# A change to a kernel

A Trainium2 kernel in Tile for eight cores. Each change is traced through the code before it is run; then its result is given, and at the end why.

## The inputs

From the reference program:

~~~python
D_MODEL = 1024
BATCH = 1
SEQ = 512
DEPTH = 2
CTX_LEN = 256
GRID_W = 64
ROPE_THETA = 10000.0
RMS_EPS = 1e-6
QBLK = 128
NEG_INF = -1e30
N_BRANCH = 3
MLA_HEADS = 8
MLA_NOPE = 64
MLA_ROPE = 32
MLA_V = 64
MLA_Q_RANK = 384
MLA_KV_RANK = 256
MLA_WIDTH = MLA_HEADS * MLA_V
MLA_SCALE = (MLA_NOPE + MLA_ROPE) ** -0.5
SWA_HEADS = 8
SWA_KV_HEADS = 2
SWA_GROUP = SWA_HEADS // SWA_KV_HEADS
SWA_HEAD_DIM = 64
SWA_WIDTH = SWA_HEADS * SWA_HEAD_DIM
SWA_KV_WIDTH = SWA_KV_HEADS * SWA_HEAD_DIM
WINDOW = 128
SWA_BAND = QBLK + 2 * WINDOW
SWA_SCALE = SWA_HEAD_DIM ** -0.5
AX_HEADS = 8
AX_KV_HEADS = 2
AX_GROUP = AX_HEADS // AX_KV_HEADS
AX_HEAD_DIM = 64
AX_WIDTH = AX_HEADS * AX_HEAD_DIM
AX_KV_WIDTH = AX_KV_HEADS * AX_HEAD_DIM
AX_SCALE = AX_HEAD_DIM ** -0.5
KV_SPLITS = (MLA_KV_RANK, MLA_ROPE, SWA_KV_WIDTH, SWA_KV_WIDTH, AX_KV_WIDTH, AX_KV_WIDTH)
Q_SPLITS = (MLA_Q_RANK, SWA_WIDTH, AX_WIDTH, MLA_WIDTH, SWA_WIDTH, AX_WIDTH, N_BRANCH * D_MODEL)
def setup_float32(seed: int = 0) -> dict:
    key = jax.random.key(0)
    ks = jax.random.split(key, 20)
    D = D_MODEL
    f32 = jnp.float32
    def nrm(k, shape, scale):
        return jax.random.normal(k, shape, f32) * scale
    return {
        'x': nrm(ks[0], (BATCH, SEQ, D), 1.0),
        'c': nrm(ks[1], (BATCH, D), 1.0),
        'ctx': nrm(ks[2], (BATCH, CTX_LEN, D), 1.0),
        'c_ctx': nrm(ks[3], (D,), 1.0),
        'ada_w': nrm(ks[4], (DEPTH, D, 3 * D), 0.5 * D ** -0.5),
        'ada_b': nrm(ks[5], (DEPTH, 3 * D), 0.02),
        'norm_w': 1.0 + nrm(ks[6], (DEPTH, D), 0.1),
        'w_in': nrm(ks[7], (DEPTH, D, IN_WIDTH), D ** -0.5),
        'mla_q_norm': 1.0 + nrm(ks[8], (DEPTH, MLA_Q_RANK), 0.1),
        'mla_w_uq': nrm(ks[9], (DEPTH, MLA_Q_RANK, MLA_HEADS * (MLA_NOPE + MLA_ROPE)), MLA_Q_RANK ** -0.5),
        'mla_kv_norm': 1.0 + nrm(ks[10], (DEPTH, MLA_KV_RANK), 0.1),
        'mla_w_ukv': nrm(ks[11], (DEPTH, MLA_KV_RANK, MLA_HEADS * (MLA_NOPE + MLA_V)), MLA_KV_RANK ** -0.5),
        'swa_sink': nrm(ks[12], (DEPTH, SWA_HEADS), 0.5),
        'ax_q_norm': 1.0 + nrm(ks[13], (DEPTH, AX_HEAD_DIM), 0.1),
        'ax_k_norm': 1.0 + nrm(ks[14], (DEPTH, AX_HEAD_DIM), 0.1),
        'w_o_mla': nrm(ks[15], (DEPTH, MLA_WIDTH, D), MLA_WIDTH ** -0.5),
        'w_o_swa': nrm(ks[16], (DEPTH, SWA_WIDTH, D), SWA_WIDTH ** -0.5),
        'w_o_ax': nrm(ks[17], (DEPTH, AX_WIDTH, D), AX_WIDTH ** -0.5),
        'w_out': nrm(ks[18], (DEPTH, D, D), D ** -0.5),
        'final_norm_w': 1.0 + nrm(ks[19], (D,), 0.1),
    }
def setup_float32(seed=0):
    import zlib
    import numpy as np
    out = dict(_drawn_inputs(seed))
    spreads = {}
    factors = {'ctx': 4.329,
     'ada_b': 7.68,
     'norm_w': 6.974,
     'mla_q_norm': 8.0,
     'mla_w_uq': 4.461,
     'mla_kv_norm': 8.0,
     'swa_sink': 8.0,
     'ax_q_norm': 8.0,
     'ax_k_norm': 8.0}
    for name, (base, spread) in spreads.items():
        noise = np.random.default_rng([zlib.crc32(name.encode()), seed]).standard_normal(out[name].shape)
        drawn = base * np.exp(spread * noise) if base else spread * noise
        out[name] = jnp.asarray(drawn.astype(out[name].dtype))
    for name, factor in factors.items():
        out[name] = (out[name] * factor).astype(out[name].dtype)
    return out
def setup_inputs():
    return {k: jnp.asarray(v).astype(jnp.bfloat16) for k, v in setup_float32(0).items()}
~~~

## The kernel

This version passes the check below. Parts that the changes do not touch are left out, as marked.

~~~python
import numpy as np
from concourse import mybir
import concourse.bass as bass
F32 = mybir.dt.float32
F16 = mybir.dt.float16
BF = mybir.dt.bfloat16
F32R = mybir.dt.float32r
AF = mybir.ActivationFunctionType
OP = mybir.AluOpType
AX = mybir.AxisListType
RG = [list(range(8))]
EPS = 1e-6
# ... lines 13 to 15 left out
def _rope_cols(t, valid):
    row, col = t // 64, t % 64
# ... lines 18 to 46 left out
def kernel(tc, ins, outs):
    nc = tc.nc
    V, S, P, G = nc.vector, nc.scalar, nc.tensor, nc.gpsimd
# ... lines 50 to 52 left out
    qt_d = nc.inline_tensor(qt_np, name="rope_q")
# ... lines 54 to 58 left out
    with es:
        sb = es.enter_context(tc.sbuf_pool(name="sb", bufs=1))
        tmp = es.enter_context(tc.sbuf_pool(name="tmp", bufs=2))
        ppA = es.enter_context(tc.psum_pool(name="ppA", bufs=2))
        ppZ = es.enter_context(tc.psum_pool(name="ppZ", bufs=2))
        ppB = es.enter_context(tc.psum_pool(name="ppB", bufs=2))
        def psA(shape=(128, 512), dt=F32):
            return ppA.tile(list(shape), dt, tag="a", name="pa")
        def psZ(shape, dt=F32):
            return ppZ.tile(list(shape), dt, tag="z", name="pz")
        def psB(shape=(128, 2, 512), dt=F32):
            return ppB.tile(list(shape), dt, tag="b", name="pb")
        def mm(out, lhsT, rhs, start, stop):
            P.matmul(out, lhsT, rhs, start=start, stop=stop, skip_group_check=True)
        def dma(out, in_):
            nc.sync.dma_start(out=out, in_=in_)
# ... lines 75 to 97 left out
        dma(vec[48:64], ins["norm_w"].rearrange("l (j p) -> (l j) p", p=128))
        W = {}
        def gate(dst, src):
            V.tensor_copy(dst, src)
        def load_tok(l, ks, g=None):
            if ks[0] == 0:
                W["tok"] = sb.tile([128, 8, 1184], BF, name="wtok", tag="wtok")
            wv = ins["w_in"][l].rearrange("(k p) c -> p k c", p=128)
            for k in ks:
                if g is not None:
                    gate(W["tok"][0:1, k, 0:1], g)
                dma(W["tok"][:, k:k + 2, :], wv[:, k:k + 2, 0:1184])
        def load_cols(l, key, width, parts, g=None):
            if key not in W or W[key][0] != l:
                W[key] = (l, sb.tile([128, 8, width], BF, name="w" + key))
            t = W[key][1]
            wv = ins["w_in"][l].rearrange("(k p) c -> p k c", p=128)
            for o, c0, wd in parts:
                if g is not None:
                    gate(t[0:1, 0, o:o + 1], g)
                dma(t[:, :, o:o + wd], wv[:, :, bass.ds(pid * wd + c0, wd)])
        QP = ((0, 1184, 64), (64, 1696, 64))
        ZP = ((128, 2208, 64), (192, 2720, 64), (256, 3232, 64))
        GP = ((0, 3744, 128), (128, 4768, 128), (256, 5792, 128))
        def load_small(l):
            W["uq"] = sb.tile([128, 3, 96], BF, name="wuq")
            dma(W["uq"][:], ins["mla_w_uq"][l].rearrange("(k p) c -> p k c", p=128)[:, :, bass.ds(pid * 96, 96)])
            W["ukv"] = sb.tile([128, 2, 128], BF, name="wukv")
            dma(W["ukv"][:], ins["mla_w_ukv"][l].rearrange("(k p) c -> p k c", p=128)[:, :, bass.ds(pid * 128, 128)])
            W["sink"] = sb.tile([128, 1], BF, name="wsink")
            dma(W["sink"][:], ins["swa_sink"][l:l + 1, bass.ds(pid, 1)].partition_broadcast(128).rearrange("p o c -> p (o c)"))
        def load_norms(l):
            W["na"] = sb.tile([128, 128], BF, name="wna")
            dma(W["na"][:, 0:64], ins["ax_q_norm"][l:l + 1, :].partition_broadcast(128).rearrange("p o c -> p (o c)"))
            dma(W["na"][:, 64:128], ins["ax_k_norm"][l:l + 1, :].partition_broadcast(128).rearrange("p o c -> p (o c)"))
            W["nc"] = sb.tile([96, 640], BF, name="wnc")
            dma(W["nc"][:, 0:384], ins["mla_q_norm"][l:l + 1, :].partition_broadcast(96).rearrange("p o c -> p (o c)"))
# ... lines 135 to 142 stand in the diff
            W["out"] = sb.tile([128, 8, 1024], BF, name="wout", tag="wout")
            wv = ins["w_out"][l].rearrange("(k p) c -> p k c", p=128)
            for k in range(0, 8, 4):
                dma(W["out"][:, k:k + 4, :], wv[:, k:k + 4, :])
        load_tok(0, (0,))
        qtab = sb.tile([128, 4, 192], F32, name="qtab")
        eps = sb.tile([128, 1], F32, name="eps")
        G.memset(eps[:], EPS)
        ones_r = sb.tile([128, 128], F32R, name="ones_r")
        G.memset(ones_r[:].bitcast(F32), 1.0)
        vx = {}
        for b in "msa":
            vx[b] = sb.tile([128, 6, 65], F16, name="vx" + b)
            G.memset(vx[b][:, :, 64:65], 2.0)
        kB = {}
        for b, kk in (("m", 96), ("s", 64), ("a", 64)):
            kB[b] = sb.tile([kk + 1, 8, 96], F16, name="kBx" + b)
            G.memset(kB[b][kk:kk + 1], 1.0)
        dumm = sb.tile([128, 1], F32, name="dumm")
        def warm(n):
            pw = psZ((128, 384))
            for _ in range(n):
                mm(pw[:], identb, cb[:], True, True)
        def table(fn, src):
            S.activation(dumm[0:src.shape[0]], src, fn, scale=0.0, bias=eps[0:src.shape[0]])
        pv = psA((128, 16), BF)
# ... lines 169 to 172 left out
        S.activation(th[:], vc[:], AF.Tanh, scale=0.5)
        table(AF.Sqrt, th[:, 0:1])
        sc2 = tmp.tile([128, 16], F32, name="sc2")
        V.scalar_tensor_tensor(sc2[:], th[:], 1.0, vc[:], OP.add, OP.mult)
# ... lines 177 to 182 left out
        def mods(l):
            pm = psA((128, 3, 4))
            for i in range(3):
                for k in range(8):
                    mm(pm[:, i, :], ada[l][:, k, 128 * i:128 * i + 128], cs[:, k, :], k == 0, k == 7)
# ... lines 188 to 190 left out
            V.tensor_tensor(msrc[:], pm[:, :, 0:2], mlo[:], OP.add)
            mall = sb.tile([128, 8, 6], F32, name=f"mall{l}")
            return msrc, (mall[:], msrc[:].rearrange("p a b -> p (a b)"), "repeat", "R p f -> S p R f", {})
        def mods_end(l, item):
            mv = item[0].rearrange("p r (i g) -> p (r i) g", g=2)
            bias = vt[:, 24 * l:24 + 24 * l]
            nw = vt[:, 48 + 8 * l:56 + 8 * l]
            M = sb.tile([128, 24, 2], F32, name=f"M{l}")
            V.tensor_tensor(M[:], mv, bias.unsqueeze(2).to_broadcast([128, 24, 2]), OP.add)
            V.scalar_tensor_tensor(M[:, 8:16, :], M[:, 8:16, :], 1.0, nw.unsqueeze(2).to_broadcast([128, 8, 2]), OP.add, OP.mult)
# ... lines 201 to 205 left out
        def xchg(*groups):
            outs_ = [it[0] for g in groups for it in g]
            with tc.collective(replica_groups=RG, shared_outs=outs_, sems=len(groups)) as cc:
                incs = []
                for sem, items in zip(cc.sems, groups):
                    incs.append(0)
                    for dst, src, kind, pat, sizes in items:
                        incs[-1] += cc.remote_dma_broadcast_einops(dst, src, remote_sem=sem, sizes=sizes, **{kind: pat})
                for sem, inc, items in zip(cc.sems, incs, groups):
                    cc.wait_inc(sem, inc, acquire=[it[0] for it in items])
        M = [None, None]
        msrc, mit = mods(0)
        load_tok(0, (2, 4, 6), msrc[0:1, 0, 0:1])
        dma(id16[:], i16_d[:, :])
        rown = sb.tile([96, 192], F32, name="rown")
# ... lines 221 to 228 stand in the diff
            px = psA((128, 4, 96), BF)
            for j in range(4):
                P.transpose(px[:, j, :], xs[:, 512 * hf + 128 * j:512 * hf + 128 * j + 128], identb[0:96, 0:96])
            xt_ = sb.tile([128, 4, 96], F32, name=f"xT0{hf}", tag=f"xT0{hf}")
            V.tensor_copy(xt_[:].rearrange("d j (p q) -> d j q p", q=6), px[:].rearrange("d j (q p) -> d j q p", q=6))
            xT0.append(xt_)
        pv2 = psA((128, 64), BF)
# ... lines 236 to 241 left out
        rqm = qtab[:, :, 128:192]
        def swp(ap):
            return ap.rearrange("p (a s d) -> p a s d", a=2, s=2)
        def tables(l):
            na = W["na"]
# ... lines 247 to 250 left out
            V.tensor_tensor(kc[:, 2, :], rown[:, 0:64], wk, OP.mult)
            for s in range(2):
                V.tensor_tensor(swp(ks_[:, 2, :])[:, :, s], swp(rown[:, 64:128])[:, :, s], swp(wk)[:, :, 1 - s], OP.mult)
            V.tensor_copy(kc[:, 3, :], kc[:, 2, :])
            V.tensor_copy(ks_[:, 3, :], ks_[:, 2, :])
        def qtables(l):
            wq = W["na"][:, 0:64]
            if l == 0:
                V.tensor_copy(cosq[:, 0:4, 0], qtab[:, :, 0:64])
                V.tensor_copy(sinq[:, :, 0], qtab[:, :, 64:128])
                G.memset(cosq[:, 4:6, 0], 1.0)
                V.tensor_copy(cosq[:, 4:6, 1], wq.unsqueeze(1).to_broadcast([128, 2, 64]))
            V.tensor_tensor(cosq[:, 0:4, 1], qtab[:, :, 0:64], wq.unsqueeze(1).to_broadcast([128, 4, 64]), OP.mult)
            for a in range(2):
                for s in range(2):
                    o0, i0 = 32 * a + 16 * s, 32 * a + 16 * (1 - s)
                    V.tensor_tensor(sinq[:, :, 1, o0:o0 + 16], qtab[:, :, 64 + o0:80 + o0],
                                    wq[:, i0:i0 + 16].unsqueeze(1).to_broadcast([128, 4, 16]), OP.mult)
# ... lines 269 to 274 left out
        wi = {"m": 0, "s": 1, "a": 2}
        def layer(l, xT):
            hl = l == 0
            nparts = 2 if hl else 1
            nT = 96 if l == 0 else 64
            nj = 6 if l == 0 else 4
            nq = 768 if l == 0 else 512
            jgroups = ((0, 4), (4, 2)) if nj == 6 else ((0, 4),)
            M_ = M[l]
            pr = psA((128, 96))
            for hf in range(2):
                sq = tmp.tile([128, 4, 96], F32R, name=f"sq{hf}", tag=f"t3b{hf}", bufs=1)
# ... lines 287 to 293 stand in the diff
            h = tmp.tile([128, 8, 96], F32, name="h", tag="t3a", bufs=1)
            hh = sb.tile([128, 8, 96], F16, name="hh")
            if hl:
                hlo = sb.tile([128, 8, 96], F16, name="hlo", tag="hlo")
            def q4(t, hf):
# ... lines 299 to 304 left out
            for hf in range(2):
                if hl:
                    V.tensor_tensor(q4(h, hf), xT[hf][:], rsb, OP.mult)
                else:
                    V.tensor_tensor(pq(q4(h, hf)), pq(xT[hf][:]), mb(8, hf), OP.mult)
            for hf in range(2):
                if hl:
                    V.tensor_tensor(pq(q4(h, hf)), pq(q4(h, hf)), mb(8, hf), OP.mult)
                    V.tensor_tensor(pq(q4(h, hf)), pq(q4(h, hf)), mb(0, hf), OP.add)
                    S.copy(q4(hh, hf), q4(h, hf))
                else:
                    V.tensor_tensor(q4(h, hf), q4(h, hf), rsb, OP.mult)
                    V.tensor_tensor(pq(q4(hh, hf)), pq(q4(h, hf)), mb(0, hf), OP.add)
            Hh = sb.tile([128, 8, 8, 96], F16, name="Hh")
            xi = [[(Hh[:], hh[:], "repeat", "R p k t -> S p k R t", {})]]
            if hl:
# ... lines 321 to 323 left out
            xchg(*xi)
            if hl:
                tables(0)
                load_cols(0, "qz", 320, ZP, hlo[0:1, 0, 0:1])
            wt = W["tok"]
# ... lines 329 to 356 left out
            kBs = sb.tile([64, 2, 8, 96], F16, name="kBs", tag="kBs")
# ... lines 358 to 362 left out
            def kchain(b, src):
# ... lines 364 to 368 left out
                for s in range(2):
                    V.tensor_tensor(Kt[:].rearrange("p g d -> p (g d)").rearrange(n4, s=2, d=16)[:, :, s],
                                    src.rearrange(n4, s=2, d=16)[:, :, 1 - s],
                                    ks_[:, 2 * bi:2 * bi + 2].rearrange("p g d -> p (g d)").rearrange(n4, s=2, d=16)[:, :, s], OP.mult)
                V.tensor_tensor(Kr[:], s3, kc[:, 2 * bi:2 * bi + 2], OP.mult)
                V.tensor_tensor(Kr[:], Kr[:], Kt[:], OP.add)
                if b == "a":
                    V.tensor_tensor(Kr[:], Kr[:], ss[:].unsqueeze(2).to_broadcast([96, 2, 64]), OP.mult)
                if hl:
# ... lines 378 to 384 left out
            def kcopy(b, K3):
                bi = "sa".index(b)
                if hl:
# ... lines 388 to 393 left out
                    S.copy(heads(kBs, bi), pk[0:64, 2:4].unsqueeze(2).to_broadcast([64, 2, 4, 96]))
                else:
# ... lines 396 to 399 left out
                    e1(heads(kBs, bi), pk[:].unsqueeze(2).to_broadcast([64, 2, 4, 96]))
            Ka = kchain("a", akp)
            for b, src in (("a", avp), ("s", svp)):
                vsrc[b] = sb.tile([96, 2, 4, 64], F16, name="v" + b)
                S.copy(vsrc[b][:], src.rearrange("p (g d) -> p g d", g=2).unsqueeze(2).to_broadcast([96, 2, 4, 64]))
            Ks = kchain("s", skp)
            kcopy("a", Ka)
# ... lines 407 to 414 stand in the diff
            pq_ = psB((128, 2, 4, 128))
            def qproj(Ht):
                for j in range(nj):
                    for k in range(8):
                        mm(pq_[:, j // 4, j % 4, :], tokj(Ht, j, k), wh[:, k, 0:128],
                           (k == 0) and Ht is Hh and j % 4 == 0, (k == 7) and (Ht is not Hh or not hl))
            qproj(Hh)
            if hl:
                qproj(Hl)
            q32 = tmp.tile([128, nj, 2, 64], F32, name="q32", tag="q32", bufs=1)
            for j0, n in jgroups:
                S.copy(q32[:, j0:j0 + n].rearrange("p j b d -> p j (b d)"), pq_[:, j0 // 4, 0:n])
            zt = sb.tile([128, 6, 192], F32, name="zt")
            tz = sb.tile([128, 6, 192], F16, name="tzz")
            def zproj(j):
                pz = psZ((128, 2, 192))
# ... lines 431 to 442 stand in the diff
                        fillq.pop(0)()
            def gunits(b, hf):
                st = {}
# ... lines 446 to 455 stand in the diff
                            S.activation(gsrc[:, 4 * hf:4 * hf + 4, b, :], src, AF.Tanh, scale=0.5)
                        else:
                            S.activation(gsrc[:, :, b, :], src, AF.Tanh, scale=0.5)
                return [lambda k0=k0: unit(k0) for k0 in (0, 2, 4, 6)]
            for b in (2, 1, 0):
                for hf in range(2 if nT == 96 else 1):
                    fillq += gunits(b, hf)
            KR = tmp.tile([96, 2, 32], F32, name="KR", bufs=1)
            for s in range(2):
                V.tensor_tensor(swp(KR[:, 1])[:, :, s], swp(kr)[:, :, 1 - s], swp(rown[:, 160:192])[:, :, s], OP.mult)
            V.tensor_tensor(KR[:, 0], kr, rown[:, 128:160], OP.mult)
            V.tensor_tensor(KR[:, 0], KR[:, 0], KR[:, 1], OP.add)
            KRh = tmp.tile([96, nparts, 32], F16, name="KRh", bufs=1)
# ... lines 469 to 474 stand in the diff
            S.activation(ssc[:, 0:1], ssc[:, 0:1], AF.Sqrt, scale=1.0 / 384, bias=eps[0:96])
            rsc = tmp.tile([96, 2], F32, name="rsc")
            V.reciprocal(rsc[:], ssc[:])
            cn = tmp.tile([96, 640], F32, name="cn", tag="t3c", bufs=1)
            V.scalar_tensor_tensor(cn[:, 384:640], ckv, rsc[:, 1:2], W["nc"][:, 384:640], OP.mult, OP.mult)
            V.scalar_tensor_tensor(cn[:, 0:384], cq, rsc[:, 0:1], W["nc"][:, 0:384], OP.mult, OP.mult)
            cn16 = tmp.tile([96, nparts, 640], F16, name="cn16", tag="t3d", bufs=1)
            S.copy(cn16[:, 0, :], cn[:])
# ... lines 483 to 493 stand in the diff
            krs = sb.tile([64, 96], F16, name="krs")
            S.copy(krs[0:32 * nparts, :], pkr[0:32 * nparts, :])
            C = sb.tile([128, nparts * 5, 8, 96], F16, name="C", tag="wout")
            kmh = sb.tile([96, 8, 96], F16, name="kmh")
            gr = {"a": [], "s": []}
            kA = {}
            for b in "as":
                bi = "sa".index(b)
                if hl:
                    kA[b] = sb.tile([128, 8, 96], F16, name="kA_" + b)
                    gr[b].append((kA[b][:], kAs[:, bi], "rearrange", A2A, {}))
                gr[b].append((kB[b][0:64], kBs[:, bi], "rearrange", A2A, {}))
            gv_ = [(vx[b][:, :, 0:64], vsrc[b][:].rearrange("p g s d -> p (g s) d"), "rearrange", A2AV, {"q": 6}) for b in "as"]
            g2 = [(C[:], csrc[:], "repeat", "R p k t -> S p k R t", {})]
            if hl:
                g2.append((kmh[64:96], krs[0:32], "repeat", "R p f -> S p R f", {}))
                g2.append((kB["m"][64:96], krs[32:64], "repeat", "R p f -> S p R f", {}))
# ... lines 511 to 520 stand in the diff
            V.tensor_reduce(qss[:], qsq[:], AX.X, OP.add)
            qrt = tmp.tile([128, nj], F32, name="qrt")
            S.activation(qrt[:], qss[:], AF.Sqrt, scale=1.0 / 64, bias=eps[:])
            table(AF.Tanh, qrt[:, 0:1])
            qrs = tmp.tile([128, nj], F32, name="qrs")
# ... lines 526 to 530 left out
            for s in range(2):
                V.tensor_tensor(tv[:, :, s, :], qv[:, :, 1 - s, :], sv4[:, :, s, :], OP.mult)
            V.tensor_tensor(q32[:].rearrange("p j b d -> p (j b d)"), q32[:].rearrange("p j b d -> p (j b d)"),
                            cosq[:, 0:nj].rearrange("p j b d -> p (j b d)"), OP.mult)
            V.tensor_tensor(qf, qf, qt[:], OP.add)
            V.reciprocal(qrs[:], qrt[:])
            V.tensor_tensor(q32[:, :, 1, :], q32[:, :, 1, :], qrs[:].unsqueeze(2).to_broadcast([128, nj, 64]), OP.mult)
            QS = tmp.tile([128, nj, 2, nparts, 64], F16, name="QS", bufs=1)
            qA, qB = {}, {}
            def qfin(b):
                bi = "sa".index(b)
                S.activation(QS[:, :, bi, 0, :], q32[:, :, bi], AF.Copy, scale=0.125)
                if hl:
                    V.scalar_tensor_tensor(QS[:, :, bi, 1, :], q32[:, :, bi], 0.125, QS[:, :, bi, 0, :], OP.mult, OP.subtract)
            def qtr(b):
                bi = "sa".index(b)
                if hl:
                    qA[b] = sb.tile([128, nq], F16, name="qA" + b)
                qB[b] = sb.tile([65, 768], F16, name="qB" + b)
                for j0, n in jgroups:
                    c0 = 128 * j0
                    pp = psA((64 * nparts, 128 * n), F16)
                    for jj in range(n):
                        P.transpose(pp[:, 128 * jj:128 * jj + 128], QS[:, j0 + jj, bi].rearrange("p h d -> p (h d)"), id16[:, :])
                    if hl:
                        V.tensor_copy(qA[b][:, c0:c0 + 128 * n], pp[:])
                    S.copy(qB[b][0:64, c0:c0 + 128 * n], pp[0:64, :])
            sinkf = tmp.tile([128, 2], F32, name="sinkf")
            V.tensor_copy(sinkf[:, 0:1], W["sink"][:])
            V.tensor_scalar_mul(sinkf[:, 1:2], sinkf[:, 0:1], -1.0)
# ... lines 561 to 567 stand in the diff
                elif b == "m":
                    mq, mk = qB["m"][0:96, :], kmh[:]
                else:
                    mq, mk = qA[b][:, :], kA[b][:]
# ... lines 572 to 585 stand in the diff
                            mm(pp[:, hf, 0:384], qj, mk[:, 4 * hf:4 * hf + 4, :], True, True)
                        V.tensor_reduce(nm[:, j:j + 1], pp[:, :, 0:384], AX.XY, OP.max, negate=True)
                    else:
                        lo, hi = max(j - 1, 0), min(j + 2, 4)
                        nb = 128 * (hi - lo)
                        pp = psB((128, 1024))
                        mm(pp[:, 0:nb].rearrange("p (b n) -> p b n", n=128), qj,
                           mkb[:, :, lo:hi].rearrange("p n b -> p b n"), True, False)
                        for kb, msk in ((j - 1, mlow), (j + 1, mup)):
                            if lo <= kb < hi:
                                mm(pp[:, 128 * (kb - lo):128 * (kb - lo) + 128], identb, msk, False, False)
# ... lines 597 to 609 stand in the diff
                for j0, n in jgroups:
                    pr_ = psA((1, 128 * n))
                    for jj in range(n):
                        mm(pr_[:, 128 * jj:128 * jj + 128], nm16[:, j0 + jj:j0 + jj + 1], id16[:, :], True, True)
                    (V.tensor_copy if j0 else S.copy)(qB[b][kk:kk + 1, 128 * j0:128 * (j0 + n)], pr_[:])
            def ctok(j, k):
                return blk(C[:, k])[:, :, j]
            m32 = tmp.tile([128, nj, 96], F32, name="m32", tag="t3a", bufs=1)
            def uq():
                for j0, n in jgroups:
                    pm_ = psA((128, n, 96))
                    for j in range(n):
                        for i in range(nparts):
                            for k in range(3):
                                mm(pm_[:, j, :], ctok(j0 + j, 5 * i + k), W["uq"][:, k, :], (i == 0) and (k == 0), (k == 2) and (i == nparts - 1))
                    S.copy(m32[:, j0:j0 + n], pm_[:])
            QM = tmp.tile([128, nj, nparts, 96], F16, name="QM", tag="t3d", bufs=1)
            qB["m"] = sb.tile([97, 768], F16, name="qBm")
            if hl:
                qml = sb.tile([96, nq], F16, name="qml", tag="hlo")
            def mchain():
                mt = tmp.tile([128, 4, 32], F32, name="mt", bufs=1)
                mr = m32[:, 0:4, 64:96]
                for a in range(2):
                    for s in range(2):
                        i0, o0 = 16 * a + 8 * (1 - s), 16 * a + 8 * s
                        V.tensor_tensor(mt[:, :, o0:o0 + 8], mr[:, :, i0:i0 + 8], rqm[:, :, 32 + o0:40 + o0], OP.mult)
                V.tensor_tensor(mr, mr, rqm[:, :, 0:32], OP.mult)
                V.tensor_tensor(mr, mr, mt[:], OP.add)
                S.activation(QM[:, :, 0, :], m32[:], AF.Copy, scale=MLA_SCALE)
                if hl:
                    V.scalar_tensor_tensor(QM[:, :, 1, :], m32[:], MLA_SCALE, QM[:, :, 0, :], OP.mult, OP.subtract)
            def mtr():
                for j0, n in jgroups:
                    c0 = 128 * j0
                    for i in range(nparts):
                        pp = psA((96, 128 * n), F16)
                        for jj in range(n):
                            P.transpose(pp[:, 128 * jj:128 * jj + 128], QM[:, j0 + jj, i, :], id16[:, :])
                        if i == 0:
                            S.copy(qB["m"][0:96, c0:c0 + 128 * n], pp[:])
                        else:
                            V.tensor_copy(qml[:, c0:c0 + 128 * n], pp[:])
            def ukv():
                for hf in range(2):
                    pk_ = psZ((64, 384))
                    for i in range(nparts):
                        for k in range(2):
                            mm(pk_[:], W["ukv"][:, k, 0:64], C[:, 5 * i + 3 + k, 4 * hf:4 * hf + 4, :],
# ... lines 659 to 661 left out
                    if hl:
                        S.copy(kmh[0:64, r4], src)
                        V.tensor_tensor(kB["m"][0:64, r4], src, kmh[0:64, r4], OP.subtract)
                    else:
                        S.copy(kB["m"][0:64, r4], src)
                pvm = psA((128, 6, 64))
                for c in range(6):
                    for k in range(2):
# ... lines 670 to 676 stand in the diff
                    passes = [(kmh[:], qB["m"][0:96, :]), (kmh[:], qml[:, :]), (kB["m"][:], qB["m"][:])]
                else:
                    passes = [(kA[b][:], qA[b][:, :]), (kB[b][:], qB[b][:])]
                band = b == "s"
                PT = tmp.tile([128, 6, 512], F16, name="PT", tag="PT")
                po = psA((128, nj, 65))
                first = True
                def pv(j, c, lhsT, stop):
                    nonlocal first
                    mm(po[:, j, :], lhsT, vx[b][:, c, :], first, stop)
                    first = False
                def rng(c):
                    return (max(c - 1, 0), min(c + 2, 4)) if band and c < 4 else (0, 4)
                def st(c):
                    lo, hi = rng(c)
                    w = 128 * (hi - lo)
                    sc = psZ((128, w))
                    for pi, (kt_, qt_) in enumerate(passes):
                        mm(sc[:], blk(kt_)[:, :, c], qt_[:, 128 * lo:128 * hi], pi == 0, pi == len(passes) - 1)
                    if band and c < 4:
                        for qb_, msk in ((c + 1, mup), (c - 1, mlow)):
                            if lo <= qb_ < hi:
                                mm(sc[:, 128 * (qb_ - lo):128 * (qb_ - lo) + 128], identb, msk, False, True)
                    S.activation(PT[:, c, 0:w], sc[:], AF.Exp)
# ... lines 701 to 704 left out
                steps = [lambda c=c: st(c) for c in (4, 5, 0, 1, 2, 3)]
                after = [lambda c=c: pvs(c) for c in (4, 5, 0, 1, 2, 3)]
                if nj == 6:
                    def stc():
                        sc = psZ((128, 2, 256))
                        for c in range(2):
                            for pi, (kt_, qt_) in enumerate(passes):
                                mm(sc[:, c, :], blk(kt_)[:, :, 4 + c], qt_[:, 512:768], pi == 0, pi == len(passes) - 1)
                        S.activation(PTc[:], sc[:], AF.Exp)
# ... lines 714 to 718 left out
                    steps.insert(0, stc)
                    after.insert(0, pvc)
                lag = 2
                for n_ in range(len(steps) + lag):
                    if n_ < len(steps):
# ... lines 724 to 733 stand in the diff
                    V.reciprocal(den[:, 0:nj], den[:, 0:nj])
                else:
                    V.reciprocal(den[:, 0:nj], po[:, :, 64])
                zi = 64 * wi[b]
                on = tmp.tile([128, nj, 64], F32, name="on", tag="tz")
                V.tensor_tensor(on[:], po[:, :, 0:64], den[:, 0:nj].unsqueeze(2).to_broadcast([128, nj, 64]), OP.mult)
                osrc = sb.tile([128, nj, 64], F16, name="osrc" + b)
                V.tensor_tensor(osrc[:], on[:], zt[:, 0:nj, zi:zi + 64], OP.mult)
                OT[b] = sb.tile([nT, 8, 64], F16, name="OT" + b)
                return (OT[b][:], osrc[:], "rearrange", A2AT, {"p": 16})
            yacc = [tmp.tile([128, 4, nT], F32, name=f"yacc{hf}", tag=f"t3b{hf}", bufs=1) for hf in range(2)]
            y16 = [sb.tile([128, 4, nT], F16, name=f"y16{hf}") for hf in range(2)]
            def otr(b):
                pO = psA((128, 4, nT), F16)
                for kc_ in range(4):
                    P.transpose(pO[:, kc_, :], OT[b][:, 2 * kc_:2 * kc_ + 2, :].rearrange("t r d -> t (r d)"), id16[0:nT, 0:nT])
                OZ[b] = sb.tile([128, 4, nT], F16, name="OZ" + b)
                S.copy(OZ[b][:].rearrange("f k (p q) -> f k q p", q=nj), pO[:].rearrange("f k (q p) -> f k q p", q=nj))
            def finish(b, n_):
                if b == "m":
                    table(AF.Sqrt, OZ[b][:, 0, 0:1])
                for hf in range(2):
                    pp = psB((128, 4, 128))
                    for jj in range(4):
                        j = 4 * hf + jj
                        for q in range(4):
                            mm(pp[:, jj, 0:nT], W["o"][:, wi[b], q, 128 * j:128 * j + 128], OZ[b][:, q, :], q == 0, q == 3)
                    gv = gd[:, 4 * hf:4 * hf + 4, wi[b], :]
                    if n_ == 0:
                        V.scalar_tensor_tensor(yacc[hf][:], gv, 1.0, pp[:, :, 0:nT], OP.add, OP.mult)
                    else:
# ... lines 765 to 817 stand in the diff
            pw_ = [psB((128, 4, 128)) for _ in range(2)]
            for hf, kk_ in ((0, 0), (1, 0), (0, 1), (1, 1)):
                for jj in range(4):
                    j = 4 * hf + jj
                    for k in range(4):
                        mm(pw_[hf][:, jj, 0:nT], W["out"][:, 4 * kk_ + k, 128 * j:128 * j + 128], y16[kk_][:, k, :],
                           (kk_ == 0) and (jj == 0) and (k == 0), (kk_ == 1) and (k == 3))
            for hf in range(2):
                pp = pw_[hf]
                xt_ = sb.tile([128, 4, nT], F32, name=f"xT{l + 1}{hf}", tag=f"xT{(l + 1) % 2}{hf}")
# ... lines 828 to 831 left out
                V.tensor_tensor(xview, pp[:, :, 0:nT].rearrange("d j (p q) -> d j p q", q=nj),
                                M_[:, 16 + 4 * hf:20 + 4 * hf, 0:nj].unsqueeze(2).to_broadcast([128, 4, 16, nj]), OP.mult)
                V.tensor_tensor(xview, xview, xT[hf][:].rearrange("d j (p q) -> d j p q", q=6)[:, :, :, 0:nj], OP.add)
# ... lines 835 to 838 left out
        dma(id32[:], i32_d[:, :])
        x2 = layer(1, x1)
        fnw = sb.tile([64, 1024], BF, name="fnw", tag="kBs")
        dma(fnw[:], ins["final_norm_w"][:].unsqueeze(0).partition_broadcast(64).rearrange("p o c -> p (o c)"))
# ... lines 843 to 845 left out
        for hf in range(2):
            pf = psA((64, 512))
# ... lines 848 to 852 left out
        V.tensor_tensor(fr[:], fs[:, 0:1], fs[:, 1:2], OP.add)
        S.activation(fr[:], fr[:], AF.Sqrt, scale=1.0 / 1024, bias=eps[0:64])
# ... lines 855 to 869 left out
~~~

## The check

Each version is built for the chip and then run in the instruction-level simulator with its race detector on. The run must end, and the outputs must be finite and agree with the reference within bounds. A version can fail by a data race, a semaphore race, a deadlock, NaN or inf, wrong values, a read of memory that it has not written, or a refusal by the build. The simulator fills memory that was never written with NaN and refuses most reads of bytes that still belong to an earlier tile. Tile gives a tile its slot at its first write; tiles of one tag take their slots in the order in which the code first writes them, while other ready work may be reordered; a deadlock over slots is found when the kernel is built.

## Change 1, to the kernel above

~~~diff
--- before.py
+++ after.py
@@ -135,8 +135,7 @@
             dma(W["nc"][:, 384:640], ins["mla_kv_norm"][l:l + 1, :].partition_broadcast(96).rearrange("p o c -> p (o c)"))
         def load_o(l):
             W["o"] = sb.tile([128, 3, 4, 1024], BF, name="wo", tag="wo")
-            if l == 0:
-                G.tensor_copy(W["o"][0:1, 2, 0, 0:1], kB["a"][0:1, 0, 0:1])
+            G.tensor_copy(W["o"][64:65, 2, 0, 0:1], kB["m"][64:65, 0, 0:1])
             for b, nm in ((2, "w_o_ax"), (1, "w_o_swa"), (0, "w_o_mla")):
                 dma(W["o"][:, b], ins[nm][l].rearrange("(k p) c -> p k c", p=128))
         def load_out(l):
@@ -221,8 +220,8 @@
         dma(rown[:], own_d[bass.ds(pid, 1)].rearrange("o p d -> (o p) d"))
         load_norms(0)
         load_cols(0, "qz", 320, QP)
+        dma(qtab[:], qt_d[:, :, :])
         load_small(0)
-        dma(qtab[:], qt_d[:, :, :])
         xchg([mit])
         xT0 = []
         for hf in range(2):
@@ -287,7 +286,7 @@
                 S.activation(sq[:], xT[hf][:], AF.Square)
                 for j in range(4):
                     mm(pr[:], ones_r[:], sq[:, j, :], (hf == 0) and (j == 0), (hf == 1) and (j == 3))
-            warm(8)
+            warm(14)
             rs = tmp.tile([128, 96], F32, name="rs", bufs=1)
             S.activation(rs[:], pr[:], AF.Sqrt, scale=1.0 / 1024, bias=eps[:])
             V.reciprocal(rs[:], rs[:])
@@ -407,8 +406,6 @@
             tokseg(2, 1)
             cq = pts[2][:]
             kcopy("s", Ks)
-            if hl:
-                load_cols(0, "g", 384, GP, kBs[0:1, 0, 7, 95:96])
             wh = W["qz"][1]
             def tokj(Ht, j, k):
                 return blk(Ht[:, k])[:, :, j]
@@ -431,12 +428,11 @@
                 for jj in range(2):
                     for k in range(8):
                         mm(pz[:, jj, :], tokj(Hh, j + jj, k), wh[:, k, 128:320], k == 0, k == 7)
-                S.activation(tz[:, j:j + 2, :], pz[:], AF.Tanh, scale=0.5)
                 S.copy(zt[:, j:j + 2, :], pz[:])
-            wg = W["g"][1]
             gsrc = sb.tile([128, 8, 3, nT], F16, name="gsrc", tag="gsrc")
             gd = sb.tile([128, 8, 3, nT], F16, name="gd")
             fillq = []
+            inatt = [False]
             def fill(n):
                 for _ in range(n):
                     if fillq:
@@ -446,10 +442,10 @@
                 c0 = 128 * b
                 def unit(k0):
                     if k0 == 0:
-                        st["p"] = psZ((128, 384 if nT == 96 else 512))
+                        st["p"] = (psA if inatt[0] else psZ)((128, 384 if nT == 96 else 512))
                     for k in range(k0, k0 + 2):
                         rhs = Hh[:, k, 4 * hf:4 * hf + 4, :] if nT == 96 else blk(Hh[:, k])[:, :, 0:4]
-                        mm(st["p"][:], wg[:, k, c0:c0 + 128], rhs, k == 0, k == 7)
+                        mm(st["p"][:], W["g"][1][:, k, c0:c0 + 128], rhs, k == 0, k == 7)
                     if k0 == 6:
                         src = st["p"][:].rearrange("p (r t) -> p r t", t=nT)
                         if nT == 96:
@@ -469,6 +465,8 @@
             S.copy(KRh[:, 0], KR[:, 0])
             if hl:
                 V.tensor_tensor(KRh[:, 1], KR[:, 0], KRh[:, 0], OP.subtract)
+            if hl:
+                qtables(0)
             S.activation(junk[:, 0:256], ckv, AF.Square, accum_out=ssc[:, 1:2])
             S.activation(ssc[:, 1:2], ssc[:, 1:2], AF.Sqrt, scale=1.0 / 256, bias=eps[0:96])
             S.activation(junk[:, 0:384], cq, AF.Square, accum_out=ssc[:, 0:1])
@@ -483,11 +481,15 @@
             if hl:
                 V.tensor_tensor(cn16[:, 1, :], cn[:], cn16[:, 0, :], OP.subtract)
             csrc = sb.tile([128, nparts * 5, 96], F16, name="csrc")
+            if not hl:
+                zproj(0)
             for i in range(nparts):
                 pc = psA((128, 5, 96), F16)
                 for k in range(5):
                     P.transpose(pc[:, k, :], cn16[:, i, 128 * k:128 * k + 128], id16[0:96, 0:96])
                 (V.tensor_copy if i else S.copy)(csrc[:, 5 * i:5 * i + 5, :], pc[:])
+            if hl:
+                load_cols(0, "g", 384, GP, csrc[0:1, 9, 95:96])
             pkr = psA((64, 96), F16)
             for i in range(nparts):
                 P.transpose(pkr[32 * i:32 * i + 32, :], KRh[:, i], id16[0:96, 0:96])
@@ -511,10 +513,8 @@
             else:
                 g2.append((kB["m"][64:96], krs[0:32], "repeat", "R p f -> S p R f", {}))
             xchg(gr["a"] + gr["s"], gv_ + g2)
-            for j in range(0, nj, 2):
+            for j in range(0 if hl else 2, nj, 2):
                 zproj(j)
-            if hl:
-                qtables(0)
             qsq = tmp.tile([128, nj, 64], F32, name="qsq", tag="junk", bufs=1)
             V.tensor_tensor(qsq[:], q32[:, :, 1, :], q32[:, :, 1, :], OP.mult)
             qss = tmp.tile([128, nj], F32, name="qss")
@@ -561,7 +561,7 @@
             er = tmp.tile([128, 6], F32, name="er")
             kdim = {"m": 96, "s": 64, "a": 64}
             NM = {}
-            def maxpass(b, nf):
+            def maxunits(b):
                 kk = kdim[b]
                 if not hl:
                     mq, mk = qB[b][0:kk, :], kB[b][0:kk]
@@ -572,14 +572,13 @@
                 band = b == "s"
                 nm = tmp.tile([128, 6], F32, name="nm")
                 mkb = blk(mk)
-                for j in range(nj):
+                def unit(j):
                     qj = mq[:, 128 * j:128 * j + 128]
-                    if j:
-                        fill(nf)
                     if j >= 4:
-                        pp = psA((128, 256))
-                        mm(pp[:], qj, mkb[:, :, 4:6], True, True)
-                        V.tensor_reduce(nm[:, j:j + 1], pp[:], AX.X, OP.max, negate=True)
+                        pp = psA((128, 2, 256))
+                        for jj in range(2):
+                            mm(pp[:, jj], mq[:, 128 * (4 + jj):128 * (5 + jj)], mkb[:, :, 4:6], True, True)
+                        V.tensor_reduce(nm[:, 4:6], pp[:], AX.X, OP.max, negate=True)
                     elif not band:
                         pp = psB((128, 2, 512))
                         for hf in range(2):
@@ -597,13 +596,16 @@
                         for cc_ in range(2):
                             mm(pp[:, nb + 128 * cc_:nb + 128 * cc_ + 128], qj, mkb[:, :, 4 + cc_], nb + 128 * cc_ == 512, True)
                         V.tensor_reduce(nm[:, j:j + 1], pp[:, 0:nb + 256], AX.X, OP.max, negate=True)
-                nm16 = tmp.tile([128, 6], F16, name="nm16", tag="nm16" + b)
-                NM[b] = nm16
-                if band:
-                    V.tensor_scalar(nm16[:, 0:nj], nm[:, 0:nj], sinkf[:, 1:2], None, OP.min)
-                    S.activation(er[:, 0:nj], nm16[:, 0:nj], AF.Exp, bias=sinkf[:, 0:1])
-                else:
-                    V.tensor_copy(nm16[:, 0:nj], nm[:, 0:nj])
+                def last():
+                    nm16 = tmp.tile([128, 6], F16, name="nm16", tag="nm16" + b)
+                    NM[b] = nm16
+                    if band:
+                        V.tensor_scalar(nm16[:, 0:nj], nm[:, 0:nj], sinkf[:, 1:2], None, OP.min)
+                        S.activation(er[:, 0:nj], nm16[:, 0:nj], AF.Exp, bias=sinkf[:, 0:1])
+                    else:
+                        V.tensor_copy(nm16[:, 0:nj], nm[:, 0:nj])
+                us = [lambda j=j: unit(j) for j in ((0, 1, 2, 3, 4) if nj == 6 else range(4))]
+                return us + [last]
             def row(b):
                 kk = kdim[b]
                 nm16 = NM[b]
@@ -670,7 +672,14 @@
                         mm(pvm[:, c, :], ctok(c, 3 + k), W["ukv"][:, k, 64:128], k == 0, k == 1)
                 S.copy(vx["m"][:, :, 0:64], pvm[:])
             OZ, OT = {}, {}
-            def attend(b, hooks={}):
+            def zst(b):
+                zi = 64 * wi[b]
+                V.scalar_tensor_tensor(zt[:, 0:nj, zi:zi + 64], tz[:, 0:nj, zi:zi + 64], 1.0,
+                                       zt[:, 0:nj, zi:zi + 64], OP.add, OP.mult)
+            def attend(b, side=(), hooks={}):
+                side = list(side)
+                fill(len(fillq) % 4)
+                inatt[0] = True
                 if not hl:
                     passes = [(kB[b][:], qB[b][:])]
                 elif b == "m":
@@ -724,10 +733,15 @@
                         steps[n_]()
                     if n_ in hooks:
                         hooks[n_]()
+                    if side and n_ < len(steps):
+                        side.pop(0)()
                     if n_ >= lag:
                         if n_ >= len(steps):
                             fill(2)
                         after[n_ - lag]()
+                for f_ in side:
+                    f_()
+                inatt[0] = False
                 den = tmp.tile([128, 6], F32, name="den")
                 if band:
                     V.scalar_tensor_tensor(den[:, 0:nj], er[:, 0:nj], 2.0, po[:, :, 64], OP.mult, OP.add)
@@ -765,53 +779,56 @@
                         t_ = tmp.tile([128, 4, nT], F32, name="ty", tag="tz")
                         V.scalar_tensor_tensor(t_[:], gv, 1.0, pp[:, :, 0:nT], OP.add, OP.mult)
                         V.tensor_tensor((yacc if n_ == 1 else y16)[hf][:], yacc[hf][:], t_[:], OP.add)
-            if hl:
-                load_o(0)
+            load_o(l)
+            if hl:
                 ada[1] = sb.tile([128, 8, 384], BF, name="ada1", tag="ada")
                 dma(ada[1][:], ins["ada_w"][1].rearrange("(k p) c -> p k c", p=128))
                 load_tok(1, (0, 2, 4, 6))
             qfin("a")
+            qtr("a")
             qfin("s")
-            qtr("a")
-            maxpass("a", 1)
+            S.activation(tz[:, 0:nj], zt[:, 0:nj], AF.Tanh, scale=0.5)
+            mu = maxunits("a")
+            for u in mu[:-1]:
+                u()
+                fill(2)
+            mu[-1]()
             qtr("s")
             uq()
-            maxpass("s", 2)
-            mchain()
             row("a")
             ukv()
+            load_out(l)
+            it = attend("a", maxunits("s"), {0: lambda: zst("a"), 5: mchain})
+            xchg([it])
             row("s")
             mtr()
-            V.scalar_tensor_tensor(zt[:, 0:nj].rearrange("p j d -> p (j d)"), tz[:, 0:nj].rearrange("p j d -> p (j d)"), 1.0,
-                                   zt[:, 0:nj].rearrange("p j d -> p (j d)"), OP.add, OP.mult)
-            maxpass("m", 2)
-            fill(99)
-            if not hl:
-                load_o(1)
-            load_out(l)
             if hl:
                 load_norms(1)
                 load_cols(1, "qz", 320, QP + ZP)
+            it = attend("s", maxunits("m"), {0: lambda: zst("s")})
+            xchg([it])
+            fill(99)
+            if hl:
                 _, mit1 = mods(1)
             xs2 = [[(gd[:].rearrange("p r b t -> p r (b t)"), gsrc[:].rearrange("p r b t -> p r (b t)"), "rearrange", A2A, {})]]
             if hl:
                 xs2.append([mit1])
             xchg(*xs2)
-            it = attend("a")
+            row("m")
+            def mid():
+                zst("m")
+                if hl:
+                    load_cols(1, "g", 384, GP)
+                    load_small(1)
+                otr("a")
+            it = attend("m", (), {1: mid, 5: lambda: otr("s")})
             xchg([it])
-            row("m")
-            it = attend("s")
-            xchg([it])
-            if hl:
-                load_cols(1, "g", 384, GP)
-                load_small(1)
+            finish("a", 0)
+            finish("s", 1)
+            if hl:
                 M[1] = mods_end(1, mit1)
                 tables(1)
                 qtables(1)
-            otr("a")
-            it = attend("m", {2: lambda: finish("a", 0), len(kB) + 3: lambda: otr("s")})
-            finish("s", 1)
-            xchg([it])
             otr("m")
             finish("m", 2)
             xn = []
~~~

### Trace

1. Hunks in order.
   - `load_o`: the gate becomes `G.tensor_copy(W["o"][64:65, 2, 0, 0:1], kB["m"][64:65, 0, 0:1])` in both layers.
   - The `qtab` DMA goes ahead of `load_small(0)`. `warm(8)` becomes `warm(14)` (one psZ tile).
   - `load_cols(0,"g")` moves behind csrc, gated by `csrc[0:1, 9, 95:96]`; `wg` becomes a late `W["g"][1]`.
   - `zproj` loses its tanh; layer 1 runs `zproj(0)` early; `qtables(0)` moves earlier.
   - Fill units take psA inside `attend`, psZ outside.
   - `maxpass` becomes the list `maxunits`; context blocks 4 and 5 share one psA tile.
   - New `zst`; `attend` gets `side` and aligns fillq.
   - The tail is reordered: `ukv`, `load_out`, the three attends, `mods(1)`, weight loads, `finish`.

2. Gate of `load_o`. Who writes row 64 of `kB["m"]`? In layer 0 `g2` has `(kB["m"][64:96], krs[32:64], ...)`, in layer 1 `(kB["m"][64:96], krs[0:32], ...)`. Both go through `xchg(gr["a"] + gr["s"], gv_ + g2)`, whose `wait_inc(..., acquire=...)` names the tile, ahead of `load_o(l)`. The repeat pattern fills all eight R positions, so index 0 is written. Both operands are SBUF on partition 64, and GpSimd may use SBUF. The element is overwritten by the b=2 DMA, a tracked write after write. In layer 1 the "wo" slot is freed by layer 0's `finish("m", 2)`, which waits for nothing in layer 1. Closed.

3. `load_cols(0,"g")`. In layer 0 csrc has 2*5 = 10 rows; i=1 writes rows 5 to 9 before the gate, so index 9 exists. Does a fill unit read `W["g"]` before it is bound? The first printed `fill` is in the `mu` loop, far later. Does a layer 0 unit see layer 1's binding? `load_cols(1,"g")` is in `mid`, inside `attend("m")`, after `fill(99)`. The queue is empty there.

4. z path. Layer 0 runs zproj at j=0,2,4; layer 1 at 0 and then 2 from `range(2, 4, 2)`. Thus zt[:, 0:nj] is complete before `S.activation(tz[:, 0:nj], zt[:, 0:nj], AF.Tanh, scale=0.5)`. Only then does `zst` overwrite zt in place, with zi = 128, 64, 0 for a, s, m. Each runs once: hook 0 of a, hook 0 of s, `mid` at hook 1 of m. Each precedes that attend's `osrc`. The product (tanh+1)*z is unchanged.

5. `qtables(0)`: it reads qtab and `W["na"]`, loaded before layer 0; `load_norms(1)` comes after. Its readers (`cosq[:, 0:nj]`) come later. The allocation of cosq is in left-out lines, but `qtables` is called inside the same layer as before, after them.

6. `maxunits`, j=4: `pp = psA((128, 2, 256))` is 2048 bytes, one bank. Two matmuls each have start=True on disjoint columns. Does the second destroy the first? The Trainium skill's PSUM page says `first_mm` clears bits, not data, and neither region accumulates afterwards. The reduction over X of [128,2,256] yields [128,2] for `nm[:, 4:6]`. Columns 0 to 3 come from units 0 to 3, so `nm[:, 0:nj]` is full. Layer 1 uses range(4) and never takes this branch.

7. fillq counts. Layer 0: 3*2*4 = 24 units. The `mu` loop has five units with fill(2): 10 gone, 14 left. Entry to attend a runs 14 % 4 = 2, closing the psZ group opened at unit 8; 12 left. Inside, n_ = 7 and 8 run two each: one whole psA group; 8 left. Attend s: 8 % 4 = 0, another whole group; 4 left; `fill(99)` takes them with `inatt` False. Layer 1: 12 units, 8 gone in `mu`, 4 in attend a, none after. No group straddles a change of pool.

8. PSUM slots, psA bufs=2. In attend, po takes one slot from its first `pv` (n_=2) to `on`. Layer 0 side: six entries at n_=0..5, unit 4 at n_=4 on the second slot, released by its reduction. The fill group starts at n_=7, after the side list is empty, and frees its slot with its Tanh at n_=8. In attend m, `otr("a")` at n_=1 precedes po's first write and `otr("s")` at n_=5 uses the other slot. No third live psA tile arises.
   psZ: one group is open during `ukv`, as units 8 and 9 are done. `pk_` for hf 0 takes the other slot and is released by its evacuations before hf 1 needs one. The remaining units 10 and 11 depend on nothing in `ukv`. No cycle. Side units use psB otherwise, each reduced at once.

9. Tag "wout" is shared by C and `W["out"]`, bufs=1. `load_out(l)` moved up, ahead of `row("s")` and `mtr()`: does a later line read C? C is read through `ctok` in `uq` and the v part of `ukv`, and directly in `ukv`; both calls precede `load_out(l)`. The passes use kmh, kA, kB, qA, qml and qB. Closed by `ukv()` standing before `load_out(l)`.

10. Operands of the interleaved max passes. `maxunits("s")` is evaluated after `qtr("s")`. `maxunits("m")` in the call of attend s needs `qB["m"][0:96]` and kmh: `mchain` ran at hook 5 of attend a (n_ reaches 8 in layer 0, 7 in layer 1), `mtr()` follows, kmh[0:64] is from `ukv` and kmh[64:96] from g2. In layer 1 `kB["m"][0:64]` is from `ukv`. `NM["s"]` and er are set by `last` within attend a, before `row("s")`; `NM["m"]` within attend s, before `row("m")`. Row 96 of `qB["m"]` is written by `row("m")` before attend m reads `qB["m"][:]`. The nm tag has two slots for three tiles, and a's is released by its `last` well before m's first write.

11. Layer 1 loads inside layer 0. `load_cols(1,"qz")` follows every use of `wh`. `load_small(1)` in `mid` follows `uq`, `ukv` and the sinkf copy. `tables(1)` and `qtables(1)` follow `load_norms(1)` and layer 0's kchain and q chain. `mods_end(1, mit1)` follows the `xs2` exchange. Each is ordered by tile dependencies.

12. Exchanges: a, s, xs2, m, in the same code order on every core. gsrc is complete before xs2 through `fill(99)`; gd is read only by `finish`, which now follows xs2. `OT["a"]` and `OT["s"]` are acquired before their `otr`. finish runs a, s, m with n_ = 0, 1, 2, so yacc is written before it is added to.

13. No new SBUF tag or larger tile appears. The riskiest access is `load_out` into C's slot, closed by `ukv()` before it; next comes the psA sharing during attend, closed by the aligned groups of four. Left-out lines (`pvs`, `pvc`, `blk`) leave a remainder of doubt. The forecast is a pass.

Verdict before the run: it passes the check (chance of passing: 83 in 100).

### Result

The version passed the check.

## Why change 1 passed

A near version deadlocked:

~~~text
concourse.bass_interp.DeadlockException: Deadlock detected!
Tile pa_1071 (needed by I-1072, InstMatmult from kernel.py::72) is waiting for a slot of tag 'a' of pool 'ppA' (bufs=2); all of that tag's slots are held by pa_1019, pa_955.
Tile wg_1202 (needed by I-1203, InstDMACopy from kernel.py::74) is waiting for a slot of tag 'wg' (without tag= or offset=, a tile's tag is its name) of pool 'sb' (bufs=1); all of that tag's slots are held by wg_564.
If the tiles on a line above must be live at the same time, raise bufs= for their tag or give some of them another tag.
[cut]
~~~

From that version to this one:

~~~diff
--- before.py
+++ after.py
@@ -679,4 +679,5 @@
             def attend(b, side=(), hooks={}):
                 side = list(side)
+                fill(len(fillq) % 4)
                 inatt[0] = True
                 if not hl:
~~~

The tightest place is `ppA`, with `bufs=2`. `inatt` makes a fill group opened inside `attend` take a psA slot while `po` holds the other. In layer 0 the queue has 24 units and the `mu` loop runs 10, so 14 remain and the group opened by its ninth unit is half done. `fill(len(fillq) % 4)` runs 2 units before `inatt[0] = True`; 12 remain. The two late `fill(2)` calls then open and close one whole psA group.

Without that line, the first of those calls finishes the psZ group and the second opens a psA group that stays half done after attend a. In attend s, `po` takes the other slot; unit 4 of `maxunits("m")` needs a third, and the closing units come only after the side list. This fits the message: likely pa_1071 is that unit's tile, and pa_955 and pa_1019 the fill group and `po`. The `wg_1202` line follows: unfinished fill units still hold `wg_564`. The deciding rule, two slots per tag and first writes in code order, here with PE kept to the written order by `tc.manual_schedule` in the left-out lines, comes from the code, the stated check and the message. Not run: which ids are which.

On a chip. No chip run of this version is shown, and a pass in the simulator leaves that open.

The trace in hindsight. The forecast was right. Steps 7 and 8 decided it: 24 - 10 = 14, 14 % 4 = 2, then 12, 8 and 4, and in layer 1 12 - 8 = 4, then 0, all recount correctly, and no group stays half done while `po` and a side unit need psA. Step 5 rested on left-out lines for the allocation of `cosq`, and step 13 named `pvs`, `pvc` and `blk` as unseen; the pass settles both doubts for the simulator. It also settles the doubts over reuse of the `wout` slot and over the late binding of `W["g"]`.

To carry over. When work cut into multi-step accumulation groups is interleaved with code that holds a slot of the same PSUM tag, count the queued steps at each entry and check that no group stays half open while another tile of that tag is needed first.
